# Building the Winograd token operands: PSUM source, engine of the low-part subtractions, and pacing of the deferred splits in the input projection

A Trainium2 kernel in Tile, reviewed for correctness before it was run.

## The reference

~~~python
import jax, jax.numpy as jnp
from jax import lax
import numpy as np
D_MODEL = 1024
BATCH = 1
SEQ = 1024
DEPTH = 2
GRID_W = 64
BLOCK_Q = 128
CHUNK = 128
ROPE_THETA = 10000.0
EPS = 1e-6
A_HEADS = 8
A_KV_HEADS = 2
A_HEAD_DIM = 64
A_WIDTH = A_HEADS * A_HEAD_DIM
A_KV_WIDTH = A_KV_HEADS * A_HEAD_DIM
B_GROUPS = 4
B_GROUP_DIM = 128
B_WIDTH = B_GROUPS * B_GROUP_DIM
M_HEADS = 4
M_HEAD_DIM = 128
M_WIDTH = M_HEADS * M_HEAD_DIM
MEM_LEN = 256
N_BRANCH = 3
BRANCH_WIDTH = 512
IN_SPLITS = (A_WIDTH, A_KV_WIDTH, A_KV_WIDTH, A_WIDTH,
             B_WIDTH, B_WIDTH, B_WIDTH,
             M_WIDTH, M_WIDTH,
             N_BRANCH * D_MODEL)
IN_WIDTH = sum(IN_SPLITS)
kernel_name = "hybrid_gqa_gmlp_memory_encoder"
def _split_points():
    pts, acc = [], 0
    for s in IN_SPLITS[:-1]:
        acc += s
        pts.append(acc)
    return pts
def rms_norm(x, g):
    xf = x.astype(jnp.float32)
    y = xf * lax.rsqrt(jnp.mean(xf * xf, axis=-1, keepdims=True) + EPS)
    return (y * g.astype(jnp.float32)).astype(x.dtype)
def layer_norm(x, g, b):
    xf = x.astype(jnp.float32)
    mu = jnp.mean(xf, axis=-1, keepdims=True)
    xc = xf - mu
    y = xc * lax.rsqrt(jnp.mean(xc * xc, axis=-1, keepdims=True) + EPS)
    return (y * g.astype(jnp.float32) + b.astype(jnp.float32)).astype(x.dtype)
def axial_rope_tables(seq):
    rows = seq // GRID_W
    row = jnp.repeat(jnp.arange(rows, dtype=jnp.float32), GRID_W)
    col = jnp.tile(jnp.arange(GRID_W, dtype=jnp.float32), rows)
    n_freq = A_HEAD_DIM // 4
    inv = ROPE_THETA ** (-jnp.arange(n_freq, dtype=jnp.float32) / n_freq)
    ang = jnp.stack([row[:, None] * inv, col[:, None] * inv], axis=1)
    return jnp.cos(ang), jnp.sin(ang)
def apply_axial_rope(x, cos, sin):
    b, s, h, d = x.shape
    x5 = x.reshape(b, s, h, 2, 2, d // 4)
    x1, x2 = x5[..., 0, :], x5[..., 1, :]
    c = cos[None, :, None].astype(x.dtype)
    sn = sin[None, :, None].astype(x.dtype)
    out = jnp.stack([x1 * c - x2 * sn, x2 * c + x1 * sn], axis=-2)
    return out.reshape(b, s, h, d)
def gqa_axial_attention(q, k, v, q_g, k_g, cos, sin):
    bsz, seq, _ = q.shape
    grp = A_HEADS // A_KV_HEADS
    q = apply_axial_rope(rms_norm(q.reshape(bsz, seq, A_HEADS, A_HEAD_DIM), q_g), cos, sin)
    k = apply_axial_rope(rms_norm(k.reshape(bsz, seq, A_KV_HEADS, A_HEAD_DIM), k_g), cos, sin)
    v = v.reshape(bsz, seq, A_KV_HEADS, A_HEAD_DIM)
    scale = A_HEAD_DIM ** -0.5
    nblk = seq // BLOCK_Q
    qb = q.reshape(bsz, nblk, BLOCK_Q, A_KV_HEADS, grp, A_HEAD_DIM).transpose(1, 0, 3, 4, 2, 5)
    kt = k.transpose(0, 2, 1, 3)
    vt = v.transpose(0, 2, 1, 3)
    def one_block(qblk):
        s = jnp.einsum('bkgqd,bksd->bkgqs', qblk, kt,
                       preferred_element_type=jnp.float32) * scale
        p = jax.nn.softmax(s, axis=-1)
        return jnp.einsum('bkgqs,bksd->bkgqd', p.astype(vt.dtype), vt)
    o = lax.map(one_block, qb)
    return o.transpose(1, 0, 4, 2, 3, 5).reshape(bsz, seq, A_WIDTH)
def chunked_spatial_gating(u, v, ln_g, ln_b, w_s, b_s):
    bsz, seq, _ = v.shape
    v = layer_norm(v, ln_g, ln_b)
    vc = v.reshape(bsz, seq // CHUNK, CHUNK, B_GROUPS, B_GROUP_DIM)
    mixed = jnp.einsum('gpq,bnqgc->bnpgc', w_s, vc) + b_s.T[None, None, :, :, None]
    return u * mixed.reshape(bsz, seq, B_WIDTH)
def memory_cross_attention(q, mem_n, w_kv):
    bsz, seq, _ = q.shape
    kv = mem_n @ w_kv
    k, v = jnp.split(kv, 2, axis=-1)
    k = k.reshape(bsz, -1, M_HEADS, M_HEAD_DIM)
    v = v.reshape(bsz, -1, M_HEADS, M_HEAD_DIM)
    q = q.reshape(bsz, seq, M_HEADS, M_HEAD_DIM)
    s = jnp.einsum('bshd,bmhd->bhsm', q, k,
                   preferred_element_type=jnp.float32) * (M_HEAD_DIM ** -0.5)
    p = jax.nn.softmax(s, axis=-1)
    o = jnp.einsum('bhsm,bmhd->bshd', p.astype(v.dtype), v)
    return o.reshape(bsz, seq, M_WIDTH)
def setup_inputs(seed: int = 0) -> dict:
    key = jax.random.key(seed)
    ks = jax.random.split(key, 16)
    nrm = jax.random.normal
    f32 = jnp.float32
    return {
        "x": nrm(ks[0], (BATCH, SEQ, D_MODEL), f32),
        "mem": nrm(ks[1], (BATCH, MEM_LEN, D_MODEL), f32),
        "norm_g": 1.0 + 0.01 * nrm(ks[2], (DEPTH, D_MODEL), f32),
        "w_in": nrm(ks[3], (DEPTH, D_MODEL, IN_WIDTH), f32) * D_MODEL ** -0.5,
        "q_norm_g": 1.0 + 0.01 * nrm(ks[4], (DEPTH, A_HEAD_DIM), f32),
        "k_norm_g": 1.0 + 0.01 * nrm(ks[5], (DEPTH, A_HEAD_DIM), f32),
        "sg_ln_g": 1.0 + 0.01 * nrm(ks[6], (DEPTH, B_WIDTH), f32),
        "sg_ln_b": 0.01 * nrm(ks[7], (DEPTH, B_WIDTH), f32),
        "w_s": nrm(ks[8], (DEPTH, B_GROUPS, CHUNK, CHUNK), f32) * CHUNK ** -0.5,
        "b_s": 1.0 + 0.01 * nrm(ks[9], (DEPTH, B_GROUPS, CHUNK), f32),
        "mem_norm_g": 1.0 + 0.01 * nrm(ks[10], (DEPTH, D_MODEL), f32),
        "w_mem_kv": nrm(ks[11], (DEPTH, D_MODEL, 2 * M_WIDTH), f32) * D_MODEL ** -0.5,
        "w_br": nrm(ks[12], (DEPTH, N_BRANCH, BRANCH_WIDTH, D_MODEL), f32) * BRANCH_WIDTH ** -0.5,
        "w_out": nrm(ks[13], (DEPTH, D_MODEL, D_MODEL), f32) * D_MODEL ** -0.5,
        "final_g": 1.0 + 0.01 * nrm(ks[14], (D_MODEL,), f32),
    }
def reference(x, mem, norm_g, w_in, q_norm_g, k_norm_g, sg_ln_g, sg_ln_b, w_s, b_s,
              mem_norm_g, w_mem_kv, w_br, w_out, final_g):
    bsz, seq, d = x.shape
    cos, sin = axial_rope_tables(seq)
    pts = _split_points()
    for l in range(DEPTH):
        h = rms_norm(x, norm_g[l])
        proj = h @ w_in[l]
        qA, kA, vA, zA, uB, vB, zB, qM, zM, g_logits = jnp.split(proj, pts, axis=-1)
        yA = gqa_axial_attention(qA, kA, vA, q_norm_g[l], k_norm_g[l], cos, sin) * jax.nn.silu(zA)
        yB = chunked_spatial_gating(uB, vB, sg_ln_g[l], sg_ln_b[l], w_s[l], b_s[l]) * jax.nn.silu(zB)
        mem_n = rms_norm(mem, mem_norm_g[l])
        yM = memory_cross_attention(qM, mem_n, w_mem_kv[l]) * jax.nn.silu(zM)
        branches = jnp.stack([yA, yB, yM], axis=2)
        up = jnp.einsum('bsnw,nwd->bsnd', branches, w_br[l])
        gates = jax.nn.sigmoid(g_logits.reshape(bsz, seq, N_BRANCH, d))
        merged = jnp.sum(gates * up, axis=2)
        x = x + merged @ w_out[l]
    return rms_norm(x, final_g)
_first_inputs = setup_inputs
def setup_inputs(seed=0):
    import zlib
    import numpy as np
    out = dict(_first_inputs(seed))
    spreads = {}
    factors = {'norm_g': 5.552,
     'q_norm_g': 8.0,
     'k_norm_g': 8.0,
     'sg_ln_g': 8.0,
     'sg_ln_b': 8.0,
     'b_s': 8.0,
     'mem_norm_g': 8.0,
     'final_g': 5.754}
    for name, (base, spread) in spreads.items():
        noise = np.random.default_rng([zlib.crc32(name.encode()), seed]).standard_normal(out[name].shape)
        drawn = base * np.exp(spread * noise) if base else spread * noise
        out[name] = __import__('jax').numpy.asarray(drawn.astype(out[name].dtype))
    for name, factor in factors.items():
        out[name] = (out[name] * factor).astype(out[name].dtype)
    return out
_narrow_inputs = setup_inputs
def setup_inputs(seed=0):
    out = dict(_narrow_inputs(seed))
    wider = {'q_norm_g': 5.0,
     'k_norm_g': 4.37,
     'sg_ln_g': 4.88,
     'sg_ln_b': 4.79,
     'b_s': 5.08,
     'mem_norm_g': 3.99,
     'final_g': 6.46}
    for name, times in wider.items():
        mean = out[name].mean()
        out[name] = (mean + times * (out[name] - mean)).astype(out[name].dtype)
    return out
_drawn_inputs = setup_inputs
def setup_inputs(seed=0):
    import zlib
    import numpy as np
    out = dict(_drawn_inputs(seed))
    spreads = {}
    factors = {}
    for name, (base, spread) in spreads.items():
        noise = np.random.default_rng([zlib.crc32(name.encode()), seed]).standard_normal(out[name].shape)
        drawn = base * np.exp(spread * noise) if base else spread * noise
        out[name] = __import__('jax').numpy.asarray(drawn.astype(out[name].dtype))
    for name, factor in factors.items():
        out[name] = (out[name] * factor).astype(out[name].dtype)
    return out
~~~

## The kernel before

This version passed the check below.

Parts that the change does not touch are left out, as marked.

~~~python
from contextlib import ExitStack
import concourse.bass as bass
import concourse.tile as tile
from concourse import mybir
from concourse.masks import make_identity
from concourse._compat import with_exitstack
F32 = mybir.dt.float32
F32R = mybir.dt.float32r
AF = mybir.ActivationFunctionType
ALU = mybir.AluOpType
AX = mybir.AxisListType
PSUM = bass.MemoryType.PSUM
P = 128
T = 1024
D = 1024
NT = T // P
KT = D // P
DEPTH = 2
EPS = 1e-6
GRID_W = 64
MEM = 256
NB = 3
IN_W = 6912
Q0, K0, V0, ZA0, UB0, VB0, ZB0, QM0, ZM0, G0 = 0, 512, 640, 768, 1280, 1792, 2304, 2816, 3328, 3840
MOVING = {1: "b11", 2: "b21", 3: "b22", 4: "t4", 5: "t1", 6: "t2", 7: "t3"}
PLACE = {1: -1, 6: 1, 2: 2, 7: 4, 5: 5, 4: 7, 3: 10}
EARLY = 4
AHEAD = 7
LEAD = 3
@with_exitstack
def trunk(ctx, tc, x_in, mem, norm_g, w_in, q_norm_g, k_norm_g, sg_ln_g, sg_ln_b, w_s, b_s,
          mem_norm_g, w_mem_kv, w_br, w_out, final_g, rope_t, out):
    nc = tc.nc
    const = ctx.enter_context(tc.tile_pool(name="const", bufs=1))
    slp = ctx.enter_context(tc.tile_pool(name="slp", bufs=15))
    wp = ctx.enter_context(tc.tile_pool(name="wp", bufs=8))
    rawp = ctx.enter_context(tc.tile_pool(name="rawp", bufs=2))
    b2p = ctx.enter_context(tc.tile_pool(name="b2p", bufs=18))
    sm = ctx.enter_context(tc.tile_pool(name="sm", bufs=4))
    dram = ctx.enter_context(tc.tile_pool(name="dram", bufs=1, space=bass.MemoryType.DRAM))
    ps_t = ctx.enter_context(tc.tile_pool(name="ps_t", bufs=2, space=PSUM))
    ps_m = ctx.enter_context(tc.tile_pool(name="ps_m", bufs=1, space=PSUM))
    def slab(shape=(P, 4, 512), dt=F32R):
        return slp.tile(list(shape), dt, name="s8", tag="s8")
    def wt(shape=(P, 4, 256), dt=F32R):
        return wp.tile(list(shape), dt, name="wt", tag="wt")
    def b2(dt=F32, shape=(P, 512)):
        return b2p.tile(list(shape), dt, name="b2", tag="b2")
    wide = [None]
    def psS(dt=F32):
        return wide[0].tile([P, 1024], dt, name="psS", tag="psS")
    def psB(dt=F32):
        return wide[0].tile([P, 512], dt, name="psB", tag="psB")
    scope = [ctx.enter_context(ExitStack())]
    def banks(n):
        scope[0].close()
        wide[0] = scope[0].enter_context(tc.tile_pool(name="ps%d" % n, bufs=n, space=PSUM, reuse_waits="tile"))
    def psT(dt=F32):
        return ps_t.tile([P, 512], dt, name="psT", tag="psT")
    def psM(dt=F32):
        return ps_m.tile([P, 512], dt, name="psM", tag="psM")
    def psA(dt=F32):
        return ps_m.tile([P, 512], dt, name="psA", tag="psA")
# ... lines 64 to 71 left out
    identr = const.tile([P, P], F32R, name="identr")
    nc.vector.tensor_copy(identr, eye)
    ident = f32(identr)
    mhalf = const.tile([P, 8], F32, name="mhalf")
    nc.vector.memset(mhalf, -0.5)
    def dt_(name, shape):
        return dram.tile(list(shape), F32, name=name)
# ... lines 79 to 83 left out
    def turn(out, in_, idn=None):
        pe(nc.tensor.transpose(out, in_, ident if idn is None else idn))
    def split(h, l, src, scale=None, lo=None):
        lo = lo or nc.vector
        if scale is None:
            nc.scalar.copy(h, src)
            lo.tensor_tensor(out=l, in0=src, in1=f32(h), op=ALU.subtract)
        else:
            nc.scalar.activation(h, src, AF.Copy, scale=scale)
            return nc.vector.scalar_tensor_tensor(out=l, in0=src, scalar=scale, in1=f32(h),
                                                  op0=ALU.mult, op1=ALU.subtract)
    def rstd_of(ss, n, width):
        r = sm.tile([P, n], F32, name="rstd", tag="rstd%d" % n)
        with tc.high_priority(offset=300):
            nc.gpsimd.tensor_scalar(out=r, in0=ss, scalar1=1.0 / width, scalar2=EPS, op0=ALU.mult, op1=ALU.add)
            nc.gpsimd.tensor_tensor(out=r, in0=r, in1=mhalf[:, :n], op=ALU.pow)
        return r
    def rms_rows(x, gb, out=None):
        dump = wt((P, D), F32)
        ss = sm.tile([P, 1], F32, name="ss", tag="ss1")
        nc.scalar.activation(dump, x, AF.Square, accum_out=ss)
        r = rstd_of(ss, 1, D)
        nc.vector.scalar_tensor_tensor(out=x if out is None else out, in0=x, scalar=r, in1=gb, op0=ALU.mult, op1=ALU.mult)
    def fetch(src, c0, ncol, nk=KT, k0=0):
        raw = rawp.tile([P, nk, ncol], F32, name="raw", tag="raw")
        dma(raw, src[k0 * P:(k0 + nk) * P, c0:c0 + ncol].rearrange("(k p) n -> p k n", p=P))
        return raw
    def split_w(raw, lo=None):
        w = wt([P, 2] + [int(n) for n in raw.shape[1:]])
        tc.stamp_issue_order_token(nc.scalar.copy(w[:, 0], raw).ins, "cast")
        (lo or nc.gpsimd).tensor_tensor(out=w[:, 1], in0=raw, in1=f32(w[:, 0]), op=ALU.subtract)
        return w[:, 0], w[:, 1]
    kv_d = [dt_("kv_d%d" % l, (4, P, 4, MEM)) for l in range(DEPTH)]
    raw_kv = []
    wanted = [(l, n) for l in range(DEPTH) for n in range(4)]
    def get_kv():
        if wanted:
            l, n = wanted.pop(0)
            raw_kv.append(fetch(w_mem_kv[l], n * 256, 256))
    def memory(l):
        gb = wt((P, D), F32)
        rows = slab((P, 2, D), F32)
        dma(rows[:, 0], mem[0, :P])
        dma(gb, mem_norm_g[l].partition_broadcast(P))
        dma(rows[:, 1], mem[0, P:2 * P])
        yield
        for mt in range(2):
            rms_rows(rows[:, mt], gb)
        mTh, mTl = slab((P, KT, MEM)), slab((P, KT, MEM))
        for mt in range(2):
            for i in range(2):
                pt = psT()
                for j in range(4):
                    turn(pt[:, j * P:(j + 1) * P], rows[:, mt, (4 * i + j) * P:(4 * i + j + 1) * P])
                m = slice(mt * P, (mt + 1) * P)
                k = slice(4 * i, 4 * i + 4)
                split(mTh[:, k, m], mTl[:, k, m], pt.rearrange("p (k t) -> p k t", k=4))
        yield
        for n in range(4):
            raw = raw_kv.pop(0)
            get_kv()
            W = [split_w(raw[:, i:i + 2], nc.vector if i % 4 else nc.gpsimd) for i in range(0, KT, 2)]
            for j in range(2):
                ps = psB()[:, :256]
                c = slice(j * P, (j + 1) * P)
                for kt in range(KT):
                    wh, wl = W[kt // 2]
                    if n < 2:
                        mm3(ps, wh[:, kt % 2, c], wl[:, kt % 2, c], mTh[:, kt], mTl[:, kt], kt == 0, kt == KT - 1)
                    else:
                        mm3(ps, mTh[:, kt, c], mTl[:, kt, c], wh[:, kt % 2], wl[:, kt % 2], kt == 0, kt == KT - 1)
                s = b2(F32R, (P, 2, 256))
                split(s[:, 0], s[:, 1], ps)
                if n < 2:
                    dma(kv_d[l][2 * n + j, :, :2].rearrange("p a m -> p a m"), f32(s))
                else:
                    for h in range(2):
                        dma(kv_d[l][2 * (n - 2) + h, :, 2:, c], f32(s[:, :, h * P:(h + 1) * P]))
            yield
    class Tokens:
        def __init__(self):
            self.ops = {}
            self.later = []
        def get(self, name):
            if name not in self.ops:
                self.ops[name] = slab(), slab()
            return self.ops[name]
        def rest(self):
            return [z[2] for z in sorted(self.later, key=lambda z: (("t3", "t1", "t4").index(z[0]), z[1]))]
        def put(self, y, tt):
            c = slice((tt % 4) * P, (tt % 4 + 1) * P)
            pts = []
            for i in range(2):
                pt = (psM, psA)[i]() if tt % 2 else psT()
                for j in range(4):
                    turn(pt[:, j * P:(j + 1) * P], y[:, (4 * i + j) * P:(4 * i + j + 1) * P])
                pts.append(pt.rearrange("p (k t) -> p k t", k=4))
            if tt < 4:
                for i, name in enumerate(("b11", "b21")):
                    h, l = self.get(name)
                    split(h[:, :, c], l[:, :, c], pts[i])
                return
            four = (P, 4, P)
            tensor = nc.vector.tensor_tensor
            b12 = b2(F32, four)
            nc.scalar.copy(b12, pts[0])
            h, l = self.get("b22")
            split(h[:, :, c], l[:, :, c], pts[1])
            t1, t2, t3, t4 = (b2(F32, four) for _ in range(4))
            b11, b21 = (tuple(f32(z)[:, :, c] for z in self.get(n)) for n in ("b11", "b21"))
            tensor(out=t3, in0=pts[1], in1=b12, op=ALU.subtract)
            tensor(out=t1, in0=b12, in1=b11[0], op=ALU.subtract)
            tensor(out=t1, in0=t1, in1=b11[1], op=ALU.subtract)
            tensor(out=t2, in0=pts[1], in1=t1, op=ALU.subtract)
            h, l = self.get("t2")
            split(h[:, :, c], l[:, :, c], t2, lo=nc.gpsimd if tt < NT - 1 else nc.vector)
            tensor(out=t4, in0=b21[0], in1=t2, op=ALU.subtract)
            tensor(out=t4, in0=t4, in1=b21[1], op=ALU.add)
            def part(name, t):
                def step():
                    h, l = self.get(name)
                    split(h[:, :, c], l[:, :, c], t, lo=nc.gpsimd if tt % 2 else nc.vector)
                self.later.append((name, tt, step))
            for name, t in (("t3", t3), ("t1", t1), ("t4", t4)):
                part(name, t)
    def combos(quad):
        a11, a12, a21, a22 = (quad(j, k) for j in range(2) for k in range(2))
        tensor = nc.vector.tensor_tensor
        def part():
            return b2(F32, (P, 4, P))
        def rest():
            s1, s2 = part(), part()
            tensor(out=s1, in0=a21, in1=a22, op=ALU.add)
            tensor(out=s2, in0=s1, in1=a11, op=ALU.subtract)
            yield 6, split_w(s2)
            s3 = part()
            tensor(out=s3, in0=a11, in1=a21, op=ALU.subtract)
            yield 7, split_w(s3)
            s4 = part()
            tensor(out=s4, in0=a12, in1=s2, op=ALU.subtract)
            yield 5, split_w(s1)
            yield 4, split_w(a22)
            yield 3, split_w(s4)
        return a11, a12, rest()
    zbank = [0]
    class Block:
        def __init__(self, use):
            self.use = use
        def product(self, p, w, h):
            def mm(ps, start):
                for k in range(4):
                    mm3(ps, w[0][:, k], w[1][:, k], h[0][:, k], h[1][:, k], start and k == 0, k == 3, skip=True)
            def add(ps, t, o):
                with tc.high_priority(offset=400):
                    nc.vector.tensor_tensor(out=o, in0=ps, in1=t, op=ALU.add)
            if p == 1:
                self.X = psB()
                mm(self.X, True)
                self.c1 = b2()
                with tc.high_priority(offset=400):
                    nc.scalar.copy(self.c1, self.X)
            elif p == 6:
                self.Y = psB()
                mm(self.Y, True)
                self.u2 = b2()
                add(self.Y, self.c1, self.u2)
            elif p == 2:
                mm(self.X, False)
                self.use(0, 0, self.X, True)
            elif p == 7:
                mm(self.Y, False)
                self.u3 = b2()
                add(self.Y, self.c1, self.u3)
            elif p == 5:
                zbank[0] = 1 - zbank[0]
                self.Z = psM() if zbank[0] else psA()
                mm(self.Z, True)
                add(self.Z, self.u3, self.u3)
                self.use(1, 1, self.u3, False)
            elif p == 4:
                mm(self.Y, False)
                add(self.Y, self.c1, self.c1)
                self.use(1, 0, self.c1, False)
            else:
                mm(self.Z, False)
                add(self.Z, self.u2, self.u2)
                self.use(0, 1, self.u2, False)
    def half(th):
        return slice(th * 512, (th + 1) * 512)
    class Layer:
        def __init__(self, l):
            def d(name, *shape):
                return dt_(f"{name}{l}", shape)
            self.l = l
            self.proj = d("proj_d", 10, P, T)
            self.uz = d("uz_d", 4, P, T)
            self.za = d("za_d", 4, P, T)
            self.zm = d("zm_d", 4, P, T)
            self.qm = d("qm_d", 4, P, 2, T)
            self.g = d("g_d", 3 * KT, P, T)
            self.yb = d("yb_d", 4, P, 2, T)
            self.k = d("k_d", 2, P, 2, T)
            self.v = d("v_d", P, 2, NT, P)
            self.qs = d("qs_d", 2, NT, P, 512)
    def blocks(L):
        def silu2(z):
            t = b2()
            nc.scalar.activation(t, z, AF.Tanh, scale=0.5)
            nc.vector.scalar_tensor_tensor(out=t, in0=t, scalar=1.0, in1=z, op0=ALU.add, op1=ALU.mult)
            return t
        def keep(dst):
            def use(j, th, z, bank):
# ... lines 296 to 305 left out
        def both(dst):
            got = {}
            def use(j, th, z, bank):
                got[j, th] = z
                if (0, th) in got and (1, th) in got:
                    a = silu2(got[1, th])
                    u = got[0, th]
                    (nc.gpsimd if th else nc.vector).tensor_tensor(out=a, in0=a, in1=u, op=ALU.mult)
                    dma(dst[:, half(th)], a)
            return use
        def parts(dst):
            def use(j, th, z, bank):
                h, lo = b2(F32R), b2(F32R)
                split(h, lo, z, lo=nc.vector if bank else nc.gpsimd)
                dma(dst[j][:, 0, half(th)], f32(h))
                dma(dst[j][:, 1, half(th)], f32(lo))
            return use
        def logit(dst):
            def use(j, th, z, bank):
                t = b2() if bank else z
                nc.scalar.activation(t, z, AF.Tanh, scale=0.5)
                dma(dst[j][:, half(th)], t)
# ... lines 328 to 337 left out
    def in_proj(L, H, between, side, closing):
# ... lines 339 to 347 left out
        def get_raw():
            if loads:
                cols = loads.pop(0)
                raw = rawp.tile([P, KT, 2, P], F32, name="raw", tag="raw")
                if cols[1] == cols[0] + P:
                    dma(raw.rearrange("p k j n -> p k (j n)"), src[:, cols[0]:cols[0] + 2 * P].rearrange("(k p) n -> p k n", p=P))
                else:
                    for j, c in enumerate(cols):
                        dma(raw[:, :, j], src[:, c:c + P].rearrange("(k p) n -> p k n", p=P))
# ... lines 357 to 359 left out
        def operand(b, p):
            if b < EARLY and p < 3:
                o = split_w(quad(raws[0])(b % 2, p - 1), nc.vector if p == 2 else nc.gpsimd)
                if b % 2 and p == 2:
                    raws.pop(0)
                    get_raw()
                return o
            if b not in rests:
                rests[b] = combos(quad(raws.pop(0)))
            if p < 3:
# ... lines 370 to 379 left out
        for i, (b, p) in enumerate(seq):
# ... lines 381 to 389 left out
            for r in [r for r in running if r[0] <= i][:2]:
                m = next(r[1], None)
                if m is None:
                    running.remove(r)
                else:
                    r[0] = i + m
        assert not running and not side
    class Rope:
        def __init__(self, v, tab, nh, tt, out, sq):
# ... lines 399 to 406 left out
        def turn(self):
            nh = self.nh
            ss = sm.tile([P, nh], F32, name="ssq", tag="ssq%d" % nh)
# ... lines 410 to 422 left out
    def rope_table(tab, gb, cs, scale):
        nc.vector.scalar_tensor_tensor(out=tab[:, 0], in0=cs[:, 0], scalar=scale, in1=gb.unsqueeze(1).broadcast_to([P, NT, 64]),
                                       op0=ALU.mult, op1=ALU.mult)
        g5 = gb.rearrange("p (a s f) -> p a s f", a=2, s=2)
        c5 = cs[:, 1].rearrange("p t (a s f) -> p t a s f", a=2, s=2)
        o5 = tab[:, 1].rearrange("p t (a s f) -> p t a s f", a=2, s=2)
        for a in range(2):
            for s in range(2):
                nc.vector.scalar_tensor_tensor(out=o5[:, :, a, s], in0=c5[:, :, a, s], scalar=scale,
                                               in1=g5[:, a, 1 - s].unsqueeze(1).broadcast_to([P, NT, 16]), op0=ALU.mult, op1=ALU.mult)
    tabs = [None]
    def tables(l):
        cs = wt((P, 2, NT, 64), F32)
        dma(cs, rope_t)
        t = b2()
# ... lines 438 to 440 left out
        yield 2
        tab = slab((P, 2, 2, NT, 64), F32)
        rope_table(tab[:, 0], gains[0], cs, 1.0)
        rope_table(tab[:, 1], gains[1], cs, 0.125)
        tabs[0] = tab[:, 0], tab[:, 1]
    def qkv(L, tt):
# ... lines 447 to 450 left out
        yield 4
        pt = psT()
        for f in range(2):
            turn(pt[:, f * P:(f + 1) * P], kt[:, f])
        kr = b2()
        nc.scalar.copy(kr[:, :256], pt[:, :256])
        pt = psT()
        for f in range(4):
            turn(pt[:, f * P:(f + 1) * P], qt[:, f])
        qr = b2()
        nc.scalar.copy(qr, pt)
        yield 1
        v = kr[:, P:2 * P].rearrange("p (g d) -> p g d", g=2)
# ... lines 464 to 490 left out
        yield 1
        pt = psT(F32R)
        for g in range(2):
            for i in range(2):
                turn(pt[:, (2 * g + i) * P:(2 * g + i + 1) * P], ks[:, g, i].rearrange("p s d -> p (s d)"), identr)
        o = b2(F32R)
        nc.scalar.copy(o, f32(pt))
        for g in range(2):
            dma(L.k[g, :, :, t], f32(o[:, g * 256:(g + 1) * 256]).rearrange("p (i t) -> p i t", i=2))
        yield 1
        for g in range(2):
            pt = psT(F32R)
            for h in range(4):
                turn(pt[:, h * P:(h + 1) * P], qs[g][:, h].rearrange("p s d -> p (s d)"), identr)
            o = b2(F32R)
            nc.scalar.copy(o, f32(pt))
            dma(L.qs[g, tt], f32(o))
    spat = [None]
    def spatial_consts(l):
# ... lines 510 to 517 left out
        yield 2
        pt = psT()
        for g in range(4):
            turn(pt[:, g * P:(g + 1) * P], w[:, g])
        wsT = wt((P, 4, 2, P))
        split(wsT[:, :, 0], wsT[:, :, 1], pt.rearrange("p (g q) -> p g q", g=4))
        spat[0] = gbb, wsT, bs
    def spatial(L, tt):
# ... lines 526 to 530 left out
        gbb, wsT, bs = spat[0]
        v = psT()
        for f in range(4):
            turn(v[:, f * P:(f + 1) * P], vt[:, f])
        st = sm.tile([P, 6], F32, name="st", tag="st")
        nc.vector.bn_stats(st, v)
        mv = sm.tile([P, 2], F32, name="mv", tag="mv")
# ... lines 538 to 551 left out
        for j in range(2):
            mx = psT()
            for g in range(2):
                c = slice((2 * j + g) * P, (2 * j + g + 1) * P)
# ... lines 556 to 570 left out
    def branch(L, n, y, merged, bank=psM, done=lambda d, th: None):
# ... lines 572 to 574 left out
        W = {}
        def pieces(d0):
            if d0 < KT and d0 not in W:
                for j in range(2):
                    W[d0 + j] = split_w(raws[d0 // 4][:, :, (d0 % 4 + j) * P:(d0 % 4 + j + 1) * P])
# ... lines 580 to 582 left out
        order = [(d0, th) for d0 in range(0, KT, 2) for th in range(2)]
        if not first:
            order.sort(key=lambda z: z[1])
        for d0, th in order:
            if th or not first:
                pieces(d0 + 2)
            for d in (d0, d0 + 1):
# ... lines 590 to 599 left out
                m = merged[d0 // 2][:, d % 2, half(th)]
                o = m if first else t
                with tc.high_priority(offset=200):
                    op = nc.vector.scalar_tensor_tensor(out=o, in0=t, scalar=1.0, in1=up, op0=ALU.add, op1=ALU.mult)
                if n == 0:
                    tc.stamp_issue_order_token(op.ins, "merge")
                if not first:
                    nc.gpsimd.tensor_tensor(out=m, in0=m, in1=t, op=ALU.add)
                closed.append((d, th))
                if len(closed) > 2:
                    done(*closed.pop(0))
                yield
        for z in closed:
            done(*z)
    def cross(L, after):
        kv = []
# ... lines 616 to 628 left out
        def scores(i, qh, ql):
            h, th = units[i]
            S = psS()
# ... lines 632 to 638 left out
            nm = sm.tile([P, 4], F32, name="nm4", tag="nm4")
# ... lines 640 to 642 left out
            sums = sm.tile([P, 4], F32, name="sums4", tag="sums4")
# ... lines 644 to 647 left out
            for j in range(4):
                o = slice(j * MEM, (j + 1) * MEM)
                nc.gpsimd.tensor_scalar(out=p[:, o], in0=p[:, o], scalar1=sums[:, j:j + 1], scalar2=1.0, op0=ALU.mult, op1=ALU.mult)
        def turned(i):
            p = ps.pop(i)
            parts = []
            for mt in range(2):
                pt = psT()
                for j in range(4):
                    turn(pt[:, j * P:(j + 1) * P], p[:, j * MEM + mt * P:j * MEM + (mt + 1) * P])
                parts.append((b2(F32R), b2(F32R)))
                split(*parts[mt], pt)
            return parts
        def values(i, parts):
            h, th = units[i]
            z = b2()
            dma(z, L.zm[h][:, half(th)])
            acc = psA()
            for mt in range(2):
                m = slice(mt * P, (mt + 1) * P)
# ... lines 668 to 670 left out
            nc.vector.tensor_tensor(out=z, in0=acc, in1=z, op=ALU.mult)
            split(y[th][0][:, h], y[th][1][:, h], z, 0.5)
        def more(n):
            for _ in range(n):
# ... lines 675 to 694 left out
    def attention(L, fill, after):
        kS = []
        V = None
# ... lines 698 to 708 left out
        V = slab((P, 2, NT, P))
        dma(f32(V), L.v)
        units = [(g, tt, pr) for g in range(2) for tt in range(NT) for pr in range(2)]
        n = len(units)
        pp, chunks, accs, o, y = {}, {}, {}, {}, {}
        def scores(k, hh):
# ... lines 715 to 717 left out
            S = psS()
# ... lines 719 to 722 left out
            nm = sm.tile([P, 1], F32, name="nm", tag="nm")
# ... lines 724 to 727 left out
            sums = sm.tile([P, 1], F32, name="sums", tag="sums")
            nc.scalar.activation(p, S, AF.Exp, bias=nm, accum_out=sums)
            nc.vector.reciprocal(sums, sums)
            nc.gpsimd.tensor_scalar(out=p, in0=p, scalar1=sums, scalar2=1.0, op0=ALU.mult, op1=ALU.mult)
        def turned(G):
            k, c = divmod(G, 4)
            pt = psT()
            for j in range(2):
                for h in range(2):
                    kt = 2 * c + j
                    turn(pt[:, (2 * j + h) * P:(2 * j + h + 1) * P], pp[k][:, h, kt * P:(kt + 1) * P])
            chunks[G] = b2(F32R), b2(F32R)
            with tc.high_priority(offset=100):
                split(*chunks[G], pt)
        def weigh(G):
            k, c = divmod(G, 4)
            g, tt, pr = units[k]
            if c == 0:
                accs[k] = psA()
            acc = accs[k]
            for i, pv in enumerate(chunks.pop(G)):
# ... lines 749 to 751 left out
            if c < 3:
                return
            if g not in o:
                o[g] = slab((P, 2, T), F32)
            b = b2()
# ... lines 757 to 761 left out
            nc.scalar.copy(tmp[64:], both[:64, P:])
            nc.gpsimd.tensor_tensor(out=ob[:64, t], in0=both[:64, :P], in1=tmp[:64], op=ALU.add)
            nc.gpsimd.tensor_tensor(out=ob[64:, t], in0=both[64:, P:], in1=tmp[64:], op=ALU.add)
        def finish(f, th):
            s = half(th)
            sz = b2()
            dma(sz, L.za[f][:, s])
            if th not in y:
                y[th] = slab(), slab()
            of = o[f // 2][:, f % 2, s]
            nc.vector.tensor_tensor(out=of, in0=of, in1=sz, op=ALU.mult)
            split(y[th][0][:, f], y[th][1][:, f], of, 0.5)
        for i in range(1, 3):
            query(*units[2 * i][:2])
# ... lines 776 to 785 left out
            if G + LEAD < 4 * n:
                turned(G + LEAD)
            if todo and c % 2 == 0:
                scores(*todo.pop(0))
            if k % 2 == 0 and c == 0 and k + 6 < n:
                query(*units[k + 6][:2])
            if G == 24:
                keys(1)
            if G == 4 * n - 12:
                after(y)
            if G in FINISH:
                finish(*FINISH[G])
            if G * 9 // 16 < (G + 1) * 9 // 16:
                next(fill, None)
        for _ in fill:
            pass
        for f, th in FINISH_LAST:
            finish(f, th)
    def out_proj(L, mT, x_src, half_done, done, after, resident):
        xt = {}
        def load(c):
            W = []
            for k0 in (0, 4):
                raw = fetch(w_out[L.l], c * 512, 512, 4, k0)
                W += [split_w(raw[:, i], nc.vector if i % 2 else nc.gpsimd) for i in range(4)]
            return W
        def rows(i):
            return slice(2 * i * P, (2 * i + 2) * P)
        def pair(i, cs=slice(0, D)):
            xt[i] = slab((P, 2, D), F32)
            dma(xt[i][:, :, cs], x_src[rows(i), cs].rearrange("(i p) d -> p i d", p=P))
        def products(op, tt, W, kts):
            t = slice((tt % 4) * P, (tt % 4 + 1) * P)
            for kt in kts:
                h, l = mT[tt // 4][kt // 4]
                wh, wl = W[kt]
                mm3(op, h[:, kt % 4, t], l[:, kt % 4, t], wh, wl, kt == 0, kt == KT - 1)
        def add(op, x):
            nc.vector.tensor_tensor(out=x, in0=op, in1=x, op=ALU.add)
        W = load(0)
        for th in range(2):
            if resident:
                pair(2 * th)
                pair(2 * th + 1)
            xs = []
            for i in range(4):
                tt = 4 * th + i
                if resident:
                    xs.append(xt[tt // 2][:, tt % 2, :512])
                else:
                    xs.append(b2())
                    dma(xs[i], x_src[tt * P:(tt + 1) * P, :512])
            ops = [psM(), psA(), psB(), psB()] if th else [psB() for _ in range(4)]
            steps = [(kt, i) for kt in range(KT) for i in range(4)]
            if th:
                steps.sort(key=lambda z: z[1])
            for kt, i in steps:
                products(ops[i], 4 * th + i, W, [kt])
                if kt == KT - 1:
                    tt = 4 * th + i
                    add(ops[i], xs[i])
                    half_done(tt, xs[i])
                    if not resident:
                        dma(x_mid[tt * P:(tt + 1) * P, :512], xs[i])
        W = load(1)
        for tt in range(NT):
            if not resident and tt % 2 == 0:
                pair(tt // 2, slice(512, D))
                dma(xt[tt // 2][:, :, :512], x_mid[rows(tt // 2), :512].rearrange("(i p) d -> p i d", p=P))
            op = psB()
            products(op, tt, W, range(KT))
            x = xt[tt // 2][:, tt % 2]
            add(op, x[:, 512:])
            done(tt, x)
            after(tt)
    banks(4)
    H = Tokens()
    gb = wt((P, D), F32)
    x0 = {}
    def take_x(i):
        s = slab((P, 2, D), F32)
        dma(s, x_in[0, 2 * i * P:(2 * i + 2) * P].rearrange("(i p) d -> p i d", p=P))
        x0[2 * i], x0[2 * i + 1] = s[:, 0], s[:, 1]
    def norm_x(tt):
        rms_rows(x0[tt], gb)
    def second_half(H, put):
        done = []
        def between(i):
            if i in (0, 2):
                put(NT - 2 + i // 2)
            for step in [z for z in H.rest() if z not in done][:2 if i else 0]:
                done.append(step)
                step()
        return between
    def put_x(tt):
        H.put(x0.pop(tt), tt)
    mems = [memory(0), memory(1)]
    next(mems[0])
    get_kv()
    take_x(0)
    dma(gb, norm_g[0].partition_broadcast(P))
    get_kv()
    take_x(1)
    next(mems[0])
    next(mems[0])
    next(mems[1])
    norm_x(0)
    next(mems[0])
    put_x(0)
    norm_x(1)
    take_x(2)
    next(mems[0])
    put_x(1)
    norm_x(2)
    take_x(3)
    next(mems[1])
    next(mems[0])
    put_x(2)
    norm_x(3)
    next(mems[1])
    put_x(3)
    norm_x(4)
    norm_x(5)
    next(mems[1])
    norm_x(6)
    next(mems[1])
    put_x(4)
    norm_x(7)
    next(mems[1])
    put_x(5)
    between = second_half(H, put_x)
    for l in range(DEPTH):
        L = Layer(l)
        side = [(4, tables(l))]
        side += [(27 + 9 * tt, qkv(L, tt)) for tt in range(NT)]
        side += [(95, spatial_consts(l))]
        side += [(103 + 9 * tt, spatial(L, tt)) for tt in range(NT)]
        xatt = cross(L, lambda y: start_m(y))
        in_proj(L, H, between, side, lambda: next(xatt))
        merged = []
        banks(2)
        yb = []
        for th in range(2):
            s = slab(), slab()
            for i in range(2):
                dma(f32(s[i]), L.yb[:, :, i, half(th)].rearrange("f p t -> p f t"))
            yb.append(s)
        later = []
        def start(*g):
            later.extend(g)
            for x in g:
                next(x)
        b_fill = branch(L, 1, yb, merged)
        next(b_fill)
        def start_m(y):
            m = branch(L, 2, y, merged)
            start(m, attention(L, m, lambda y: start(branch(L, 0, y, merged, psB, turned))))
        mT = [[None, None], [None, None]]
        def turned(d, th):
            if mT[th][d // 4] is None:
                mT[th][d // 4] = slab(), slab()
            h, l = mT[th][d // 4]
            tc.stamp_issue_order_token(split(h[:, d % 4], l[:, d % 4], merged[d // 2][:, d % 2, half(th)], 0.5).ins, "merge")
        xatt.send(b_fill)
        for _ in later.pop():
            pass
        banks(4)
        for _ in later.pop():
            pass
        part = []
        def square(x, name, bufs=None):
            ss = sm.tile([P, 1], F32, name=name, tag=name, bufs=bufs or 4)
            nc.scalar.activation(b2(), x, AF.Square, accum_out=ss)
            return ss
        def first_half(tt, x):
            ss = square(x, "ssp", NT)
            nc.gpsimd.tensor_scalar(out=ss, in0=ss, scalar1=1.0 / D, scalar2=EPS, op0=ALU.mult, op1=ALU.add)
            part.append(ss)
        def rstd(tt, x):
            r = sm.tile([P, 1], F32, name="rstd", tag="rstd1")
            ss = square(x[:, 512:], "ss1")
            with tc.high_priority(offset=300):
                nc.gpsimd.tensor_scalar(out=r, in0=ss, scalar1=1.0 / D, scalar2=part[tt], op0=ALU.mult, op1=ALU.add)
                nc.gpsimd.tensor_tensor(out=r, in0=r, in1=mhalf[:, :1], op=ALU.pow)
            return r
        gb = slab((P, D), F32)
        if l + 1 < DEPTH:
            dma(gb, norm_g[l + 1].partition_broadcast(P))
            H = Tokens()
            rows = {}
            def done(tt, x):
                dma(x_mid[tt * P:(tt + 1) * P, 512:], x[:, 512:])
                r = rstd(tt, x)
                nc.vector.scalar_tensor_tensor(out=x, in0=x, scalar=r, in1=gb, op0=ALU.mult, op1=ALU.mult)
                rows[tt] = x
            def after(tt):
                if tt > 1:
                    H.put(rows.pop(tt - 2), tt - 2)
            out_proj(L, mT, x_in[0], first_half, done, after, False)
            between = second_half(H, lambda tt: H.put(rows.pop(tt), tt))
        else:
            dma(gb, final_g.partition_broadcast(P))
            def half_done(tt, x):
                first_half(tt, x)
                nc.gpsimd.tensor_tensor(out=x, in0=x, in1=gb[:, :512], op=ALU.mult)
            def done(tt, x):
                r = rstd(tt, x)
                nc.scalar.activation(x[:, :512], x[:, :512], AF.Copy, scale=r)
                nc.vector.scalar_tensor_tensor(out=x[:, 512:], in0=x[:, 512:], scalar=r, in1=gb[:, 512:], op0=ALU.mult, op1=ALU.mult)
                for c in range(2):
                    cs = slice(c * 512, (c + 1) * 512)
                    dma(out[0, tt * P:(tt + 1) * P, cs], x[:, cs])
            out_proj(L, mT, x_mid, half_done, done, lambda tt: None, True)
FINISH = {110: (0, 0), 112: (1, 0), 115: (0, 1), 118: (1, 1), 121: (2, 0), 124: (3, 0)}
FINISH_LAST = ((2, 1), (3, 1))
_INS = ['x', 'mem', 'norm_g', 'w_in', 'q_norm_g', 'k_norm_g', 'sg_ln_g', 'sg_ln_b', 'w_s', 'b_s',
        'mem_norm_g', 'w_mem_kv', 'w_br', 'w_out', 'final_g']
def _rope_tables():
# ... lines 1004 to 1009 left out
    sin = np.stack([-s, s], 2).reshape(T, 64).astype(np.float32)
    return np.ascontiguousarray(np.stack([cos, sin]).reshape(2, NT, P, 64).transpose(2, 0, 1, 3))
def kernel(**inputs):
    import numpy as _np
# ... lines 1014 to 1021 left out
    for name, a in given.items():
        arrays[f"in_{name}_dram"] = a
        args.append(nc.dram_tensor(f"in_{name}_dram", a.shape, _mybir.dt.from_np(a.dtype), kind="ExternalInput").ap())
    args.append(nc.dram_tensor("out_0_dram", (1, T, D), F32, kind="ExternalOutput").ap())
# ... lines 1026 to 1030 left out
~~~

## The change

`Tokens.put` now takes all its transpose banks from the two-slot `psT` pool, so `psM` and `psA` stay free for the `Z` accumulators. The low parts of `t2`, `t3` and `t1` are subtracted on the vector engine, and only `t4`, the last of the three deferred operands, stays on gpsimd. The twelve deferred splits of the second token half are spread out, one per product after the first few products, so that they do not crowd the scalar and vector engines while the early blocks run.

~~~diff
--- before.py
+++ after.py
@@ -173,9 +173,9 @@
         def put(self, y, tt):
             c = slice((tt % 4) * P, (tt % 4 + 1) * P)
             pts = []
             for i in range(2):
-                pt = (psM, psA)[i]() if tt % 2 else psT()
+                pt = psT()
                 for j in range(4):
                     turn(pt[:, j * P:(j + 1) * P], y[:, (4 * i + j) * P:(4 * i + j + 1) * P])
                 pts.append(pt.rearrange("p (k t) -> p k t", k=4))
             if tt < 4:
@@ -195,15 +195,15 @@
             tensor(out=t1, in0=b12, in1=b11[0], op=ALU.subtract)
             tensor(out=t1, in0=t1, in1=b11[1], op=ALU.subtract)
             tensor(out=t2, in0=pts[1], in1=t1, op=ALU.subtract)
             h, l = self.get("t2")
-            split(h[:, :, c], l[:, :, c], t2, lo=nc.gpsimd if tt < NT - 1 else nc.vector)
+            split(h[:, :, c], l[:, :, c], t2, lo=nc.vector)
             tensor(out=t4, in0=b21[0], in1=t2, op=ALU.subtract)
             tensor(out=t4, in0=t4, in1=b21[1], op=ALU.add)
             def part(name, t):
                 def step():
                     h, l = self.get(name)
-                    split(h[:, :, c], l[:, :, c], t, lo=nc.gpsimd if tt % 2 else nc.vector)
+                    split(h[:, :, c], l[:, :, c], t, lo=nc.gpsimd if name == "t4" else nc.vector)
                 self.later.append((name, tt, step))
             for name, t in (("t3", t3), ("t1", t1), ("t4", t4)):
                 part(name, t)
     def combos(quad):
@@ -872,9 +872,9 @@
         done = []
         def between(i):
             if i in (0, 2):
                 put(NT - 2 + i // 2)
-            for step in [z for z in H.rest() if z not in done][:2 if i else 0]:
+            for step in [z for z in H.rest() if z not in done][:1 if i > 2 else 0]:
                 done.append(step)
                 step()
         return between
     def put_x(tt):
~~~

## The check

The check is the build for the chip, then a run in the instruction-level simulator with its race detector on. The run must end, and the outputs must be finite and agree with the reference within bounds. The ways it can end:

A. it passes
B. a data race: two accesses to the same memory (SBUF, PSUM or DRAM) that nothing orders, a PSUM bank conflict among them
C. a semaphore race: a wait that different increments can meet, or an increment or clear that is not ordered with a wait and can change what the wait sees
D. deadlock or hang: instructions wait on each other for ever, whether the build finds the cycle, the simulator stops, or the run times out
E. NaN or inf turns up in an output or on the way
F. wrong values: finite, but they differ from the reference by more than the check allows
G. a read of memory that was never written or still holds another tile's data, or an access out of bounds
H. the build refuses the kernel: no space, an operand or instruction that the hardware rules do not allow, or a check of the builder such as low-precision accumulation
I. the chip stops the program with an error

## The review, before the run

**PSUM.** Each `put` now opens two `psT` tiles, and the pool has `bufs=2`. All readers follow in the same call: for `tt < 4` the `b11` and `b21` splits, otherwise the `b12` copy, the `b22` split, and `t3` and `t2` from `pts[1]`. Nothing holds a `psT` across calls, so the next transpose only waits. Bank total: 2 (`psT`) + 2 (`psM`, `psA`) + 4 (`psB`) = 8, unchanged. Safe.

**Engines.** Moving `lo` between vector and gpsimd changes only who subtracts. The deferred sources are `b2` tiles in SBUF, so gpsimd on `t4` touches no PSUM. Numerics are unchanged. Safe.

**b2 slots (18).** No step now runs before `put(7)`, so up to twelve `t3`/`t1`/`t4` tiles are held. Add transient `b12` and `t2`, two `c1`, and the `s1` and `s2` that `combos` holds for blocks 0 and 1: 18 or more at `put(7)`, plus outputs that drain by DMA. Tight, but the deferred steps that release `t3`, `t1` and `t4` write only slabs, so they need no new `b2` slot. No cycle found.

**Slabs (15).** Seven operands times two, plus the rope `tab`, is exactly 15. `tab` now takes its slot before `t1` and `t4`. The row slabs are released by `put(7)`, so this fits.

**Pacing of the deferred steps.** This deserves the least trust. `rest()` sorts the steps as t3, t1, t4, with tt 4..7 inside each.

- Before, `[:2 if i else 0]` ran t3 at i=1,2, t1 at i=3,4 and t4 at i=5,6. All twelve were finished by i=6.
- After, `[:1 if i > 2 else 0]` runs t3 at i=3..6, t1 at i=7..10 and t4 at i=11..14.

When are they consumed? `MOVING` maps product 7 to t3, 5 to t1 and 4 to t4. The `EARLY = 4` blocks run products 1 and 2 first, as the special case `if b < EARLY and p < 3` shows. That gives eight products, indices 0..7, using only `b11` and `b21`.

The `PLACE` values are distinct modulo 7, which points to a sort key of 7·b + PLACE. The side work starting at index 27 for q, k and v agrees with it. If the early blocks follow it too, the remaining order is (0,6) at 8, (0,7) at 9, (0,5) at 10, (0,4) at 11, (1,6) at 12, (0,3) at 13. `combos` yields 6, 7, 5, 4, 3, which agrees.

- t3: complete at 6, by this order needed at 9. Good.
- t1: last piece at 10, by this order needed at 10. By this order, correct only if `between(i)` precedes the product.
- By this order, t4: pieces at 11, 12, 13, 14, needed whole at 11. By this order, at best one of four 128-column pieces has been written then. `product` multiplies all 512 columns of `h[0][:, k]` and `h[1][:, k]`.

Tile orders accesses by the order in which the code issues them. A write issued after the matmul becomes a write-after-read; it cannot supply the earlier read. `get` creates the slabs on demand, `self.ops[name] = slab(), slab()`, so a missing step raises no Python error. The loop's final `assert not running and not side` does not check the deferred steps.

The call site of `between` is left out. If it is limited to the eight early products, things are worse: only five steps run, t1 has one piece and t4 none. If it runs on every product, t4 is by this order still three products late. Passing would need product 4 of block 0 at index 14 or later, or at 15 or later if `between(i)` follows the product. The `PLACE` order, if the early blocks follow it, leaves little room for that.

The first symptom should be the matmul of product 4 (or 5) reading slab bytes that were never written or still belong to an earlier row or memory tile. The simulator refuses the stale bytes, before any output is compared.

Chances: A 22%, B 1%, C 1%, D 4%, E 6%, F 3%, G 60%, H 2%, I 1%.

Forecast: G

## The result

The version read memory that it had not written, or went out of bounds.

~~~text
RuntimeError: Attempt to read data for sbuf tensor s8_1325 (id: 195) accessed memory that's potentially conflicting with
  - s8_336 (line 44, id: 50)
~~~

## The repair

A later version passed the same check. Against the failing version:

~~~diff
--- before.py
+++ after.py
@@ -867,19 +867,19 @@
         dma(s, x_in[0, 2 * i * P:(2 * i + 2) * P].rearrange("(i p) d -> p i d", p=P))
         x0[2 * i], x0[2 * i + 1] = s[:, 0], s[:, 1]
     def norm_x(tt):
         rms_rows(x0[tt], gb)
     def second_half(H, put):
         done = []
         def between(i):
             if i in (0, 2):
                 put(NT - 2 + i // 2)
-            for step in [z for z in H.rest() if z not in done][:1 if i > 2 else 0]:
+            for step in [z for z in H.rest() if z not in done][:2 if i > 2 else 0]:
                 done.append(step)
                 step()
         return between
     def put_x(tt):
         H.put(x0.pop(tt), tt)
     mems = [memory(0), memory(1)]
     next(mems[0])
     get_kv()
     take_x(0)
~~~

## Why

The fault is the pacing line in `second_half`: `for step in [z for z in H.rest() if z not in done][:1 if i > 2 else 0]:`. The deferred splits are the only code shown that writes the operand slabs of `t3`, `t1` and `t4`. There are twelve of them: three operands times token tiles 4 to 7. Each writes one 128-column slice `c` of a high and a low slab. `rest()` orders them as t3, t1, t4.

The line before the change, `[:2 if i else 0]`, ran two per call from i=1: t3 at 1 and 2, t1 at 3 and 4, t4 at 5 and 6. The failing line runs one per call from i=3: t3 at 3 to 6 and, if the calls go that far, t1 at 7 to 10 and t4 at 11 to 14.

The readers did not move. `EARLY = 4` with `p < 3` gives eight products that use only `b11` and `b21`. The early blocks then run the other products two blocks at a time, in the order 6, 7, 5, 4, 3, which puts product 7 (t3) of block 0 at index 10, product 5 (t1) at 12 and product 4 (t4) at 14. The lines that build `seq` are left out of the print; the review's indices 9, 10 and 11 for these three products were inferred from the constants and are too early. `product` reads every column: `mm3(ps, w[0][:, k], w[1][:, k], h[0][:, k], h[1][:, k], ...)`. So a matmul meets a slab of which some 128-column slices have not been written.

This accounts for the message. The read through `s8_1325` touches bytes still recorded for `s8_336`, an earlier tile of the same tag. A slab takes its slot at its first write, so one early slice is enough to place it, while the columns of the missing slices still belong to the previous owner. A split issued after the matmul is ordered as a write after that read and cannot supply it. Python raises nothing, because `get` creates missing slabs and the loop's closing assertion covers only `running` and `side`.

The repair changes one expression, to `[:2 if i > 2 else 0]`. Now t3 runs at 3 and 4, t1 at 5 and 6, t4 at 7 and 8. All twelve splits are issued before index 10, the first product that reads any of them. That is a cure: the data is written before it is read. The repair keeps the late start and everything else in the change. The all-`psT` transposes in `put`, the vector subtraction for `t2`, and `"t4"` alone on gpsimd are therefore not the cause, since the repaired version passed with them.

Two things stay open. The message does not say whether `s8_1325` is part of `t1` or of `t4`. If `between` runs at every product, after it, t1 is complete before its reader at 12 and t4 has three slices of four at 14. If its calls stop at i=8, t1 has only two slices. The repaired version's pass shows only that calls reach at least i=8, given that all twelve splits must run. The low number of `s8_336` suggests layer 0 but does not prove it.

## On a chip

By the code, a chip would be harmed too: the matmul would multiply columns left by an earlier slab and give wrong sums, probably finite and with no error raised. This rests on the code and the simulator's message; nothing shown was run on a chip, and no skill page describes such a check in hardware.

## The review in hindsight

The forecast of G was right, and the deciding step was the count of deferred splits per call set against the product that needs them, which is at index 14 and not, as the review had it, at 11: "t4: pieces at 11, 12, 13, 14, needed whole at 11." Together with the remark that `product` multiplies all 512 columns, it gave the partly written slab that fits the message. Clearing the PSUM and engine edits was also right, since the repair leaves them in place.

The prediction that product 4 is the failing reader, with product 5 as the alternative, is still only an inference; the message names no operand. The branch in which `between` "is limited to the eight early products" is ruled out by the repair: calls ending at i=7 would give five calls of two splits, ten of twelve, and t4 would still be short.

## What to carry to other kernels

When deferred producer steps are spread out or started later, list each step's issue index beside the index of the first consumer of the whole operand, and check that the last slice comes first. Do not rely on automatic dependency tracking to pull a later write ahead of an earlier read: here one split per call instead of two left a matmul reading another tile's bytes. Where operands are created on demand and filled in slices, add an assertion that all slices are issued before the first use, because no assertion in the printed code covers them.
